# A change to a kernel

A Trainium2 kernel in raw Bass. Each change is traced through the code before it is run; then its result is given, and at the end why.

## The inputs

From the reference program:

~~~python
D_MODEL = 1024
BATCH = 1
SEQ = 256
DEPTH = 1
HEAD_DIM = 64
RWKV_HEADS = 6
RWKV_W = RWKV_HEADS * HEAD_DIM
D_DECAY_LORA = 64
D_AAA_LORA = 64
D_GATE_LORA = 128
RWKV_SPLITS = (RWKV_W, RWKV_W, RWKV_W, D_DECAY_LORA, D_AAA_LORA, D_GATE_LORA)
RWKV_COLS = sum(RWKV_SPLITS)
GN_EPS = 64e-5
NSA_Q_HEADS = 6
NSA_KV_GROUPS = 2
NSA_Q_PER_KV = NSA_Q_HEADS // NSA_KV_GROUPS
NSA_W = NSA_Q_HEADS * HEAD_DIM
NSA_KV_W = NSA_KV_GROUPS * HEAD_DIM
NSA_N_BRANCH = 3
NSA_SPLITS = (NSA_W,) + (NSA_KV_W,) * 6 + (NSA_Q_HEADS * NSA_N_BRANCH,)
NSA_COLS = sum(NSA_SPLITS)
CMP_LEN = 32
CMP_STRIDE = 16
CMP_HIDDEN = 128
SEL_LEN = 64
SEL_TOPK = 16
WINDOW = 512
Q_BLOCK = 64
FORCED_BONUS = 1e3
NEG_INF = -1e30
S5_GROUPS = 16
S5_CH = 16
S5_W = S5_GROUPS * S5_CH
S5_STATE = 64
DT_MIN = 0.001
DT_MAX = 0.1
D_MIX = RWKV_W + NSA_W + S5_W
N_IN = RWKV_COLS + NSA_COLS + S5_W
D_FF = 2816
CONV_W = 3
PLE_DIM = 256
NORM_EPS = 1e-6
DEPTH_2 = 2
N_POOL_LAYERS = DEPTH_2 // 2
ATTN_BLOCK = 128
def setup_inputs(seed=0):
    out = dict(first_inputs(seed))
    for name, value in second_inputs(seed + 1).items():
        if name != "x":
            out[name + "_2"] = value
    return out
def setup_inputs(seed=0):
    import zlib
    import numpy as np
    out = dict(_drawn_inputs(seed))
    spreads = {}
    factors = {'post_mix_norm': 3.738,
     'pre_ffn_norm': 3.498,
     'post_ffn_norm': 4.765,
     'rw_k_k': 7.73,
     'rw_k_a': 4.228,
     'rw_gn_w': 4.828,
     'rw_gn_b': 4.522,
     'cmp_pe_k': 64.0,
     'cmp_pe_v': 8.0,
     's5_lam_re': 64.0,
     's5_lam_im': 25.6,
     's5_log_dt': 26.544,
     's5_b_re': 36.896,
     's5_b_im': 35.752,
     's5_c_re': 36.808,
     's5_c_im': 36.28,
     'conv_b': 3.578,
     'ple_norm': 8.0,
     'ada_b_2': 3.27,
     'norm1_g_2': 7.089,
     'norm2_g_2': 4.892,
     'pool_scale_2': 3.654,
     'kv_norm_g_2': 8.0,
     'kv_ada_b_2': 8.0,
     'ffn_conv_b_2': 8.0}
    for name, (base, spread) in spreads.items():
        noise = np.random.default_rng([zlib.crc32(name.encode()), seed]).standard_normal(out[name].shape)
        drawn = base * np.exp(spread * noise) if base else spread * noise
        out[name] = __import__('jax').numpy.asarray(drawn.astype(out[name].dtype))
    for name, factor in factors.items():
        out[name] = (out[name] * factor).astype(out[name].dtype)
    return out
~~~

## The kernel

This version passes the check below. Parts that the changes do not touch are left out, as marked.

~~~python
import math
from contextlib import ExitStack
import concourse.bass as bass
from concourse import mybir
F32 = mybir.dt.float32
F32R = mybir.dt.float32r
ALU = mybir.AluOpType
ACT = mybir.ActivationFunctionType
AX = mybir.AxisListType
P = 128
T = 256
D = 1024
KT = D // P
FF = 2816
FT = FF // P
HD = 64
BANKS = 8
# ... lines 18 to 23 left out
GN_EPS = 64e-5
MAGIC = 12582912.0
RW_TILES = 11
# ... lines 27 to 41 left out
class Ledger:
    def __init__(self, eng, own):
        self.eng, self.own, self.count, self.open = eng, own, {}, {}
    def emit(self, ins, signal=None, value=None):
        signal = signal or self.own
        ins.then_inc(signal, 1)
        self.count[signal.name] = value or self.count.get(signal.name, 0) + 1
        self.open[signal.name] = (signal, self.count[signal.name])
    def settle(self):
        for signal, value in self.open.values():
            self.eng.wait_ge(signal, value)
        self.open = {}
def two_block_kernel(nc, a, out):
    ctx = ExitStack()
    with ctx:
        sems = {}
        def sem(name):
            if name not in sems:
                sems[name] = ctx.enter_context(nc.semaphore(name))
            return sems[name]
        def sb(name, cols, rows=P):
            return ctx.enter_context(nc.sbuf_tensor(name, [rows, cols], F32))
        def shaped(flat, *dims):
            names = "abcdef"[:len(dims)]
            return flat.rearrange(f"p ({' '.join(names)}) -> p {' '.join(names)}", **dict(zip(names, dims)))
        ident = sb("ident", P)
        ones_mean = sb("ones_mean", P)
        head_ones = sb("head_ones", P)
        head_mean = sb("head_mean", P)
# ... lines 71 to 88 left out
        drv = sb("drv", 32)
        cond = sb("cond", KT)
        mod = sb("mod", 112)
# ... lines 92 to 98 stand in the diff
                if off:
                    brief.enter_context(nc.sbuf_tensor(name + "_offset", [P, off], F32))
                flat = brief.enter_context(nc.sbuf_tensor(name, [P, math.prod(dims)], dtype))
# ... lines 102 to 104 left out
        hn = place("hn", HN, F32, KT, T)
        hn_lo = place("hn_lo", HN, F32R, KT, T)
        hn_hi = place("hn_hi", HN + KT * T, F32R, KT, T)
# ... lines 108 to 116 left out
        banks = ctx.enter_context(nc.psum_tensor("banks", [P, BANKS, 512], F32))
# ... lines 118 to 120 left out
        zs = at(0, RW_TILES, T)
# ... lines 122 to 159 left out
        W = [at(M0 + 768 * i, 3, T) for i in range(12)]
# ... lines 161 to 174 left out
        eT_lo = parts("eT_lo", 8192, KT, T)
        assert 13312 + FT * T <= HI0
        ct = at(5632, 2, 2, T)
        eT = at(8192, KT, T)
        sqb, yb, eb = eT, at(10240, KT, T), at(0, KT, T)
# ... lines 180 to 186 left out
        hn2 = at(14400, KT, T)
        hn2_lo, hn2_hi = parts("hn2_lo", 14400, KT, T), parts("hn2_hi", 16448, KT, T)
# ... lines 189 to 229 left out
        def col(name, i=0):
            return par[:, row0[name] + i:row0[name] + i + 1]
        def cols(name, n, i=0):
# ... lines 233 to 239 stand in the diff
        def kmaj(w, c0, c1, k0=0, k1=KT):
            return w.rearrange("(k p) n -> p k n", p=P)[:, k0:k1, c0:c1]
        def k256(w, i, k0=0, k1=KT):
# ... lines 243 to 291 left out
        def chunk_view(key):
# ... lines 293 to 297 left out
            return [shaped(flat, *chunk_src[key][0].shape[1:])]
        job_no = {}
        psum_ready = sem("psum_ready")
# ... lines 301 to 308 stand in the diff
            while k < n:
                m = min(n - k, P - (r + k) % P)
                pieces.append((r + k, m, src[k:k + m, :]))
# ... lines 312 to 327 left out
            return KEEP[3] if i == 9 else TM[i]
        @block.tensor
# ... lines 330 to 339 stand in the diff
                if key not in chunk_no:
                    slot = len(chunk_no) % SLOTS
# ... lines 342 to 353 left out
                if key in split or key in early:
                    k, n = KT if key in early else chunk_src[key][0].shape[1], 0
                    n = chunk_flat(key)[0].shape[1] // k
                    return [shaped(part, k, n) for part in chunk_flat(key)[1:]]
                return chunk_view(key)
            def copied(job):
# ... lines 360 to 367 stand in the diff
                    n, m = src.shape[0], src.shape[1]
                    last = nc.tensor.transpose(b[0:m, off:off + n], src, ident[0:n, 0:n])
# ... lines 370 to 400 left out
            def first_tiles(rnd, jobs, x, ks=tuple(range(KT))):
                low, high = x
                todo = []
# ... lines 404 to 413 stand in the diff
                    for n, k in enumerate(ks):
                        if t == 0:
                            pe.wait_ge(sem("x_split"), KT * (rnd + 1) + n + 1)
                        last = mm(b, w_hi[:, k, :], low[:, k, :], start=False, stop=(n == KT - 1))
# ... lines 418 to 431 stand in the diff
                    split_tile(*tiles[7], x)
                    return
                b = opened(tiles[7][0])
# ... lines 435 to 447 stand in the diff
            ada_open = []
            def ada_columns():
# ... lines 450 to 476 left out
            mean_square(0, hn)
# ... lines 478 to 483 stand in the diff
            pe.wait_ge(sem("later_in"), later_total)
# ... lines 485 to 757 left out
                copied(("ol", s))
# ... lines 759 to 768 stand in the diff
                copied(("glu", i))
# ... lines 770 to 773 left out
            def ffn(f, first, ms):
# ... lines 775 to 778 left out
                for m in range(4):
                    outs = [opened(("down", f, 2 * m + i)) for i in range(2)]
                    if m == 3:
                        current_job = current[0]
                        b_ms = opened(("ms", ms[0]))
# ... lines 784 to 790 stand in the diff
                        for i in range(2):
# ... lines 792 to 799 left out
                        if c < 2:
                            last.then_inc(sem("down_used"), 1)
# ... lines 802 to 815 stand in the diff
                w = chunk(("pgrp", 0))[0]
# ... lines 817 to 823 left out
            def projections(c):
# ... lines 825 to 838 left out
                if c == 0:
                    pe.wait_ge(sem("x_split"), KT * 9)
# ... lines 841 to 900 left out
            projection(8, "dw", "do", (hn_lo, hn_hi), (8, hn2))
            ffn(2, 9, (9, hn))
            for s in range(2):
# ... lines 904 to 916 stand in the diff
                eng.dma_start(stage[r % P:r % P + m, r // P, :], src).then_inc(signal, 16)
# ... lines 918 to 932 left out
        def _(sp):
# ... lines 934 to 953 left out
        def _(pool):
# ... lines 955 to 1048 left out
            def low_parts(keys):
                for key in keys:
                    raw, low, high = chunk_flat(key)
# ... lines 1052 to 1066 left out
        def _(dve):
            led = Ledger(dve, sem("dve_own"))
            v = nc.vector
            take0 = taker(dve)
# ... lines 1071 to 1077 left out
            def take(job):
                modulation_before(job)
                return take0(job)
            def placed(job):
                modulation_before(job)
                dve.wait_ge(*freed(job))
            def tt(o, x, y, op, signal=None, value=None):
                led.emit(v.tensor_tensor(o, x, y, op), signal, value)
            def ts(o, x, s1, op0, s2=None, op1=ALU.bypass, signal=None, value=None):
                led.emit(v.tensor_scalar(o, x, s1, s2, op0, op1) if s2 is not None else
                         v.tensor_scalar(o, x, s1, None, op0), signal, value)
            def stt(o, x, s, y, op0, op1, signal=None, value=None):
                led.emit(v.scalar_tensor_tensor(out=o, in0=x, scalar=s, in1=y, op0=op0, op1=op1), signal, value)
            def copy(o, x, signal=None, value=None):
                led.emit(v.tensor_copy(o, x), signal, value)
            def rec(o, x, signal=None):
                led.emit(v.reciprocal(o, x), signal)
            settle = led.settle
            MUL, ADD, SUB = ALU.mult, ALU.add, ALU.subtract
            def low_part(n, low, x, high):
                dve.wait_ge(sem("x_high"), KT + n + 1)
# ... lines 1099 to 1108 stand in the diff
            def early_low(c):
                raw, low, high = chunk_flat(early[c])
# ... lines 1111 to 1124 stand in the diff
            ts(drv[:, 11:14], cols("w0", 3), 0.5, MUL)
            ts(drv[:, 14:17], cols("a0", 3), 0.5, MUL)
            ts(drv[:, 17:20], cols("k_a", 3), -1.0, MUL, 1.0, ADD, signal=sem("derived"))
            dve.wait_ge(sem("later_in"), later_total)
            copy(shaped(dt_wide[0:8, :], 2, HD), dt_rows[0:8, :].unsqueeze(2).broadcast_to([8, 2, HD]), sem("dt_spread"))
# ... lines 1130 to 1136 left out
            ts(cond_wide[:, :, :], cond[:, :].unsqueeze(2).broadcast_to([P, KT, 32]), 0.5, MUL, signal=sem("cond_ready"))
# ... lines 1138 to 1438 left out
            for s in range(2):
                placed(("ol", s))
# ... lines 1441 to 1468 stand in the diff
                def product(j):
                    u = j % 2
# ... lines 1471 to 1474 left out
                def act_low(j):
                    tt(act_lo[:, j, :], act[:, j, :], act_hi[:, j, :].bitcast(F32), SUB, sem("act_split"))
# ... lines 1477 to 1498 left out
                act_low(FT - 1)
                if f:
# ... lines 1501 to 1519 stand in the diff
                stt(gsc[:, 8 * n:8 * n + 8], mod[:, c0:c0 + 8], 1.0, gn, ADD, MUL, sem("gains"))
# ... lines 1521 to 1528 left out
            for br in (1, 2):
                m = bdist[:, br, :, :]
                ts(m, m.bitcast(mybir.dt.int32), 1.0, ALU.min, FAR, MUL)
# ... lines 1532 to 1552 stand in the diff
                src = pu[:, 2 * gq:2 * gq + 2, :]
                for l in range(gq + 1):
                    sh, o = 2 ** l, pw[:, l % 2]
# ... lines 1556 to 1559 left out
                tt(src, src, inv_count[:, gq, :].unsqueeze(1).broadcast_to([P, 2, T]), MUL)
                settle()
                for i in range(2):
# ... lines 1563 to 1581 stand in the diff
                nk = P * (s + 1)
                if i >= 2:
                    dve.wait_ge(psum_ready, job_no["dp", i - 2, s] + 1)
# ... lines 1585 to 1594 left out
            def dil_out(i):
                hh, s, u = i // 2, i % 2, i % 2
                if s:
                    b = take(("dp", i, 1))
                    if i >= 2:
                        dve.wait_ge(psum_ready, job_no["dy", i - 2] + 1)
# ... lines 1601 to 1605 left out
                ts(dotok[:, s, HD * hh:HD * hh + HD], b[:, 0:HD], dst[:, i % 4, 2:3], MUL,
                   signal=freed(("dy", i))[0], value=freed(("dy", i))[1])
            dil_bias(0)
            for i in range(32):
                if i < 31:
# ... lines 1611 to 1629 stand in the diff
        @block.scalar
        def _(act_):
            led = Ledger(act_, sem("act_own"))
            take0 = taker(act_)
            sum_jobs = sorted((n, job) for job, n in job_no.items() if job[0] == "ada")
            settle = led.settle
            def af(o, x, func=ACT.Identity, signal=None, value=None, **k):
                led.emit(nc.scalar.activation(o, x, func, **k), signal, value)
            def sums_before(job):
                while sum_jobs and sum_jobs[0][0] < job_no[job]:
                    aj = sum_jobs.pop(0)[1]
                    b = take0(aj)
                    if aj[1] >= 2:
                        act_.wait_ge(psum_ready, job_no["adc", aj[1] - 2] + 1)
# ... lines 1644 to 1647 left out
            def reach(job):
                sums_before(job)
                while high_done[0] < len(split_order):
                    n = high_done[0]
                    key = split_order[n]
                    before = [split_order[n - HI_SLOTS]] if n >= HI_SLOTS else []
                    earlier = before + chunk_order[max(0, chunk_no[key] - SLOTS):max(0, chunk_no[key] - SLOTS + 1)]
                    if any(used_at[x] >= job_no[job] for x in earlier) or job_no[job] <= job_no["ol", 1]:
                        break
                    if n == 0:
                        act_.wait_ge(psum_ready, job_no["ol", 1] + 1)
                    for x in before:
                        act_.wait_ge(*chunk_used[x])
                    act_.wait_ge(*chunk_landed[key])
                    raw, _, high = chunk_flat(key)
                    af(high, raw, ACT.Identity, sem("hi_ready"))
                    high_done[0] += 1
            def take(job):
                reach(job)
                return take0(job)
            def gone(job):
                reach(job)
                act_.wait_ge(*freed(job))
            def high_part(x_hi, x, **k):
                af(x_hi, x, ACT.Identity, sem("x_high"), **k)
            act_.wait_ge(sem("stage_clear"), 2)
            stage_rows(act_, soon[1::2], sem("soon_in"))
            def sqrt_table():
                settle()
# ... lines 1677 to 1689 stand in the diff
                    act_.wait_ge(*chunk_used[early[c - 2]])
                act_.wait_ge(*chunk_landed[early[c]])
                raw, _, high = chunk_flat(early[c])
                af(high, raw, ACT.Identity, sem("early_hi"))
            stage_rows(act_, later[1::2], sem("later_in"))
            act_.dma_start(dt_rows[0:8, :], a["s5_log_dt"].rearrange("l (j g) -> (l j) g", g=2)).then_inc(sem("later_in"), 16)
# ... lines 1696 to 1704 stand in the diff
            act_.wait_ge(sem("s5_lr"), 1)
            af(s5v[:, 2, :], s5v[:, 1, :], ACT.Exp)
            act_.wait_ge(sem("s5_angle"), 1)
            af(s5v[:, 7, :], s5v[:, 5, :], ACT.Sin, sem("theta_ready"))
            af(s5v[:, 8, :], s5v[:, 6, :], ACT.Sin, sem("theta_ready"))
            act_.wait_ge(sem("derived"), 1)
            def rw(i):
                b = take(("rw", i))
                af(zs[:, i, :], b[:, 0:T], ACT.Identity, sem("shift_own"), scale=omm(i))
# ... lines 1714 to 1732 left out
            jobs = [(rw, i) for i in range(11)] + [(q_, i) for i in range(3)]
# ... lines 1734 to 1760 left out
            def nsa_exp(i):
# ... lines 1762 to 1765 left out
                for br in range(2):
                    af(nsc[:, u, br, 0:nk], nsc[:, u, br, 0:nk], ACT.Exp, sem("nsa_probs") if br else None,
                       bias=nst[:, i % 4, 0, br:br + 1], accum_out=nst[:, i % 4, 1, br:br + 1])
# ... lines 1769 to 1776 left out
            for i in range(12):
# ... lines 1778 to 1806 left out
                elif i == 8:
                    reach(("kks", 2))
                    act_.wait_ge(sem("kk_rec"), 1)
                    af(W[5], W[5], ACT.Sqrt, sem("kk_root"))
# ... lines 1811 to 1817 left out
            for s in range(2):
# ... lines 1819 to 1830 left out
                af(zs[:, 0:3, s * P:s * P + P], shaped(b[:, 0:384], 3, P), ACT.Identity, *freed(("ol", s)))
            for c in range(3):
# ... lines 1833 to 1858 stand in the diff
                parts = ("ug", "uu") if f == 0 else ("ug",)
                def own(j):
                    for x, nm in enumerate(parts):
                        b = take((nm, f, j))
                        if j >= 2:
                            act_.wait_ge(*((sem("act_ready"), j - 1) if f == 0 else freed(("uu", f, j - 2))))
                        w, bc = W0 + 2 * n + 22 * x + j, B0 + 22 * x + j
                        af(ct[:, j % 2, x, :], b[:, 0:T], ACT.Identity, sem("conv_own"), scale=par[:, w:w + 1],
                           bias=par[:, bc:bc + 1])
                def gated(j):
                    act_.wait_ge(*freed(("ug", f, j)))
                    t = ct[:, j % 2, 0, :]
                    af(t, t, ACT.Gelu_apprx_tanh if f == 0 else ACT.Silu, sem("gate_act"))
                for j in range(FT):
                    own(j)
                    if j:
                        gated(j - 1)
                gated(FT - 1)
            out_squares([("out", m) for m in range(8)], yb)
# ... lines 1878 to 1915 stand in the diff
                    for i in range(2):
                        b = take(("dk", c, br, i))
                        yield af(dk[:, u, 2 * br + i, :], b[:, 0:T], ACT.Identity, *freed(("dk", c, br, i)))
# ... lines 1919 to 1922 left out
                for br in range(3):
                    for i in range(2):
                        b = take(("dq", c, br, i))
                        yield af(dq[:, u, 2 * br + i, :], b[:, 0:T], ACT.Identity, *freed(("dq", c, br, i)),
                                 scale=0.125)
            for _ in projected(0):
                pass
            def dil_exp(i):
# ... lines 1931 to 1933 left out
                act_.wait_ge(sem("dil_max"), i + 1)
                af(dsc[:, u, 0:n], dsc[:, u, 0:n], ACT.Exp, sem("dil_probs"), bias=dst[:, i % 4, 0:1],
                   accum_out=dst[:, i % 4, 1:2])
            dil_exp(0)
            for i in range(32):
                b = take(("dp", i, 0))
                if i >= 2:
                    act_.wait_ge(psum_ready, job_no["dy", i - 2] + 1)
# ... lines 1942 to 1946 left out
                for _ in range(proj_share(i)):
                    next(coming, None)
            for j in range(4):
# ... lines 1950 to 1959 stand in the diff
            for s in range(2):
                b = take(("fin", 2 * s + 1))
                af(outt[:, s, 512:1024], b, ACT.Identity, *freed(("fin", 2 * s + 1)))
# ... lines 1963 to 1984 left out
~~~

## The check

Each version is built for the chip and then run in the instruction-level simulator with its race detector on. The run must end, and the outputs must be finite and agree with the reference within bounds. A version can fail by a data race, a semaphore race, a deadlock, NaN or inf, wrong values, a read of memory that it has not written, or a refusal by the build. The simulator fills memory that was never written with NaN and refuses most reads of bytes that still belong to an earlier tile.

## Change 1, to the kernel above

~~~diff
--- before.py
+++ after.py
@@ -92,7 +92,8 @@
         gsc = sb("gsc", 40)
         pT = shaped(sb("pT", 2 * T), 2, T)
         h = shaped(sb("h", KT * T), KT, T)
-        rs = shaped(sb("rs", 3 * T), 3, T)
+        rs = sb("rs", 16)
+        gn_small = shaped(sb("gn_small", 24), 2, 3, 2, 2)
         HN, ARENA0, ARENA = SLOTS * SLOT, SLOTS * SLOT + 2 * KT * T, 27520
         def place(name, off, dtype, *dims):
             with ExitStack() as brief:
@@ -233,7 +234,7 @@
             return par[:, row0[name] + i:row0[name] + i + n]
         omm, hw0, ha0, omka = (lambda i: drv[:, i:i + 1]), (lambda i: drv[:, 11 + i:12 + i]), \
             (lambda i: drv[:, 14 + i:15 + i]), (lambda i: drv[:, 17 + i:18 + i])
-        eps_col = drv[:, 20:21]
+        eps_col, gn_eps_col = drv[:, 20:21], drv[:, 22:23]
         def mc(layer, which, i):
             j = 48 * layer + 8 * which + i
             return mod[:, j:j + 1]
@@ -301,8 +302,30 @@
         bank_free = [sem(f"bank_free{b}") for b in range(BANKS)]
         def bank_of(job):
             return banks[:, job_no[job] % BANKS, :]
+        free_rank = {}
+        def given_back(job):
+            if job[0] in ("wd", "xs"):
+                i = job[1]
+                if i in (1, 3):
+                    return (sem("h_ready"), KT) if i == 1 else (sem("x_split"), KT * 4)
+                if i == 4:
+                    return sem("eb_scaled"), KT
+                if i == 9:
+                    return sem("hn_ready"), KT
+                if i == 7:
+                    return sem("x_split"), KT * (9 if job[0] == "wd" else 8)
+                return sem("x_split"), KT * {0: 1, 2: 3, 5: 5, 6: 7, 8: 11}[i]
+            if job[0] == "pg":
+                return sem("h_ready"), 2 * KT + job[1] + 1
+            if job[0] == "pp":
+                return sem("x_split"), KT * 5 + job[1] + 1
+            if job[0] == "dt":
+                return sem("x_split"), KT * 9 + 2 * job[1] + 2
+            if job[0] == "gw":
+                return sem("x_split"), KT + 6 + job[1]
+            return None
         def freed(job):
-            return bank_free[job_no[job] % BANKS], job_no[job] // BANKS + 1
+            return given_back(job) or (bank_free[job_no[job] % BANKS], free_rank[job])
         pieces = []
         for name, src in vecs:
             r, n, k = row0[name], src.shape[0], 0
@@ -330,10 +353,15 @@
         def _(pe):
             landed_count = [0] * SLOTS
             current = [None]
+            job_list, ranks = [], [0] * BANKS
             def opened(job):
                 n = job_no[job] = len(job_no)
+                job_list.append(job)
                 if n >= BANKS:
-                    pe.wait_ge(bank_free[n % BANKS], n // BANKS)
+                    pe.wait_ge(*freed(job_list[n - BANKS]))
+                if not given_back(job):
+                    ranks[n % BANKS] += 1
+                    free_rank[job] = ranks[n % BANKS]
                 current[0] = job
                 return banks[:, n % BANKS, :]
             def chunk(key):
@@ -360,8 +388,8 @@
                 pe.wait_ge(*freed(job))
             def mm(o, l, r, start=True, stop=True, **k):
                 return nc.tensor.matmul(o, l, r, start=start, stop=stop, **k)
-            def close(ins):
-                ins.then_inc(psum_ready, 1)
+            def close(ins, jobs=1):
+                ins.then_inc(psum_ready, jobs)
             def turn(job, pieces):
                 b, off = opened(job), 0
                 for src in pieces:
@@ -404,10 +432,9 @@
                 for job, key, c0 in jobs:
                     b = opened(job)[:, 0:T]
                     todo.append((b, [v[:, :, c0:c0 + P] for v in chunk(key)]))
-                for t, (b, (w_lo, w_hi)) in enumerate(todo):
-                    for n, k in enumerate(ks):
-                        if t == 0:
-                            pe.wait_ge(sem("x_high"), KT * (rnd + 1) + n + 1)
+                for n, k in enumerate(ks):
+                    pe.wait_ge(sem("x_high"), KT * (rnd + 1) + n + 1)
+                    for b, (w_lo, w_hi) in todo:
                         mm(b, w_hi[:, k, :], high[:, k, :], start=(n == 0), stop=False)
                         mm(b, w_lo[:, k, :], high[:, k, :], start=False, stop=False)
                 for t, (b, (_, w_hi)) in enumerate(todo):
@@ -418,14 +445,26 @@
                     close(last)
             def mean_square_of(i, b, sq, ks):
                 for k in ks:
-                    if k % 2 == 0:
-                        pe.wait_ge(sem("squares"), 4 * i + k // 2 + 1)
-                    last = mm(b[:, 0:T], ones_mean[:, :], sq[:, k, :], start=(k == 0), stop=(k == KT - 1))
+                    if k % 2 == 0 or k == KT - 1:
+                        pe.wait_ge(sem("squares"), 5 * i + (1, 1, 2, 2, 3, 3, 4, 5)[k])
+                    for s in range(2):
+                        last = mm(b[:, s:s + 1], sq[:, k, s * P:s * P + P], ones_mean[:, 0:1],
+                                  start=(k == s == 0), stop=(k == KT - 1), skip_group_check=True)
                 if ks[-1] == KT - 1:
                     close(last)
-            def projection(rnd, name, key, x, ms=None, ks=tuple(range(KT))):
+            def spread(i, scratch=True):
+                for x in range(3 if scratch else 0):
+                    opened(("xs", i, x))
+                b = opened(("wd", i))
+                pe.wait_ge(sem("rs_small"), i + 1)
+                for s in range(2):
+                    last = mm(b[:, s * P:s * P + P], rs[:, 2 + s:3 + s].broadcast_to([P, P]), ident[:, :])
+                close(last, 4 if scratch else 1)
+            def projection(rnd, name, key, x, ms=None, ks=tuple(range(KT)), then=None):
                 tiles = [((name, m), (key, m // 2), 128 * (m % 2)) for m in range(8)]
                 first_tiles(rnd, tiles[:4], x, ks)
+                if then:
+                    then()
                 for t in tiles[4:7]:
                     split_tile(*t, x)
                 if ms is None:
@@ -435,13 +474,14 @@
                 current_job = current[0]
                 b_ms = opened(("ms", ms[0]))
                 current[0] = current_job
-                mean_square_of(ms[0], b_ms, ms[1], (0, 1, 2, 3))
+                mean_square_of(ms[0], b_ms, ms[1], (0, 1, 2, 3, 4, 5))
                 w = chunk(tiles[7][1])
                 for k in range(KT):
                     last = three_passes(b[:, 0:T], [v[:, k, 128:256] for v in w], [v[:, k, :] for v in x],
                                         k == 0, k == KT - 1)
                 close(last)
-                mean_square_of(ms[0], b_ms, ms[1], (4, 5, 6, 7))
+                mean_square_of(ms[0], b_ms, ms[1], (6, 7))
+                spread(ms[0])
             def mean_square(i, sq):
                 mean_square_of(i, opened(("ms", i)), sq, tuple(range(KT)))
             ada_left = list(range(28))
@@ -478,6 +518,7 @@
             pe.wait_ge(sem("stage_clear"), 2)
             pe.wait_ge(sem("soon_in"), soon_total)
             turn(("par", 0), [stage[:, i, :] for i in range(3)])
+            spread(0)
             xz = (hn_lo, hn_hi)
             zt = [(("rw", i) if i < 11 else ("q", i - 11), ("in", i // 2), 128 * (i % 2)) for i in range(14)]
             first_tiles(-1, zt[:2], xz)
@@ -759,10 +800,21 @@
             for c in range(3):
                 b = opened(("gm", c))
                 close(mm(b[:, 0:T], head_mean[:, :], zs[:, c, :]))
+            b = opened(("gv",))
             for c in range(3):
                 pe.wait_ge(sem("gn_sq"), c + 1)
-                b = opened(("gv", c))
-                close(mm(b[:, 0:T], head_mean[:, :], zs[:, 3 + c, :]))
+                for s in range(2):
+                    o = 2 * (2 * c + s)
+                    last = mm(b[:, o:o + 2], zs[:, 3 + c, s * P:s * P + P], head_mean[:, 0::HD])
+            close(last)
+            pe.wait_ge(sem("gn_rec"), 1)
+            for c in range(3):
+                b = opened(("gw", c))
+                for s in range(2):
+                    for p in range(2):
+                        last = mm(b[p * HD:p * HD + HD, s * P:s * P + P],
+                                  gn_small[:, 1, c, s, p:p + 1].broadcast_to([P, HD]), ident[:, :])
+                close(last)
             ada(28)
             ada_columns()
             for i in range(2):
@@ -784,7 +836,7 @@
                         current[0] = current_job
                     for c in range(3):
                         if m == 3 and c:
-                            mean_square_of(ms[0], b_ms, ms[1], (2 * c - 2, 2 * c - 1))
+                            mean_square_of(ms[0], b_ms, ms[1], (0, 1, 2, 3) if c == 1 else (4, 5))
                         key = ("down", f, m, c)
                         w = chunk(key)
                         n = chunk_src[key][0].shape[1]
@@ -802,14 +854,17 @@
                             down_used[0] += 1
                             chunk_used[key] = (sem("down_used"), down_used[0])
                             used_at[key] = job_no["down", f, 2 * m] - 0.5
-                mean_square_of(ms[0], b_ms, ms[1], (4, 5, 6, 7))
+                mean_square_of(ms[0], b_ms, ms[1], (6, 7))
+                spread(ms[0], f < 2)
             mean_square(2, hn)
+            spread(2)
             ffn(0, 1, (3, sqb))
             for m in range(8):
                 tile(("pl", m), ("ple", 0), 128 * m, pT, kts=2)
             mean_square(4, sqb)
-            projection(2, "pg", "pleg", (hn_lo, hn_hi))
+            projection(2, "pg", "pleg", (hn_lo, hn_hi), then=lambda: spread(4, False))
             mean_square(5, hn)
+            spread(5)
             projection(3, "pi", "pin", (hn_lo, hn_hi))
             for m in range(8):
                 b = opened(("pp", m))
@@ -904,13 +959,18 @@
                 for f in range(2):
                     for k in range(4):
                         if s == 0:
-                            pe.wait_ge(sem("hn_ready"), 16 + 4 * f + k + 1)
+                            pe.wait_ge(sem("hn_ready"), 4 * f + k + 1)
                     turn(("fin", 2 * s + f), [hn[:, 4 * f + k, s * P:s * P + P] for k in range(4)])
         def taker(eng):
             def take(job):
                 eng.wait_ge(psum_ready, job_no[job] + 1)
                 return bank_of(job)
             return take
+        def norm_slots(i):
+            if ("xs", i, 0) not in job_no:
+                return []
+            return [bank_of(("xs", i, x))[:, 0:T] for x in range(3)]
+        second_slot = [bank_of(("wd", 7))[:, T:2 * T]]
         SMALL = 16 * 13
         def stage_rows(eng, some, signal):
             for r, m, src in some:
@@ -1099,10 +1159,32 @@
                 tt(low, x, high.bitcast(F32), SUB, sem("x_split"))
             led.emit(v.memset(stage[:, :, :], 0.0), sem("stage_clear"))
             led.emit(v.memset(eps_col, EPS), sem("stage_clear"))
+            led.emit(v.memset(gn_eps_col, GN_EPS))
+            def own_done(n):
+                dve.wait_ge(sem("dve_own"), n)
             def norm_scale(i):
                 placed(("ms", i))
-                rec(rs[:, 1, :], rs[:, 0, :])
-                settle()
+                rec(rs[:, 2:4], rs[:, 0:2], sem("rs_small"))
+                return take(("wd", i))[:, 0:T], norm_slots(i)
+            def scaled_parts(i, gain, rnd, high, low, signal, shift=None, slots=None):
+                wide, x = slots or norm_scale(i)
+                n = len(x)
+                for step in range(KT + n - 1):
+                    if step < KT:
+                        k = step
+                        if k >= n:
+                            dve.wait_ge(sem("x_split"), KT * (rnd + 1) + k - n + 1)
+                        stt(x[k % n], h[:, k, :], gain(k), wide, MUL, MUL, signal)
+                    if step >= n - 1:
+                        k = step - n + 1
+                        y = x[k % n]
+                        dve.wait_ge(sem("x_high"), KT * (rnd + 1) + k + 1)
+                        if shift is None:
+                            tt(low[:, k, :], y, high[:, k, :].bitcast(F32), SUB, sem("x_split"))
+                        else:
+                            stt(low[:, k, :], y, mod[:, shift + k:shift + k + 1], high[:, k, :].bitcast(F32), ADD, SUB,
+                                sem("x_split"))
+                return wide, x
             for j in range(4):
                 b = take(("xT", j))
                 copy(h[:, 2 * j:2 * j + 2, :], shaped(b, 2, T), *freed(("xT", j)))
@@ -1111,14 +1193,13 @@
                 dve.wait_ge(sem("early_hi"), c + 1)
                 tt(low, raw, high.bitcast(F32), SUB, sem("early_lo"))
             early_low(0)
-            norm_scale(0)
+            placed(("ms", 0))
+            rec(rs[:, 2:4], rs[:, 0:2], sem("rs_small"))
             b = take(("par", 0))
             copy(par[:, 0:384], b[:, 0:384], *freed(("par", 0)))
             settle()
-            for k in range(KT):
-                stt(hn[:, k, :], h[:, k, :], col("pre_mix", k), rs[:, 1, :], MUL, MUL, sem("hn_ready"))
-            for k in range(KT):
-                low_part(k - KT, hn_lo[:, k, :], hn[:, k, :], hn_hi[:, k, :])
+            scaled_parts(0, lambda k: col("pre_mix", k), -1, hn_hi, hn_lo, sem("x_scaled"),
+                         slots=(take(("wd", 0))[:, 0:T], norm_slots(0)))
             early_low(1)
             settle()
             ts(drv[:, 0:11], cols("mu", 11), -1.0, MUL, 1.0, ADD)
@@ -1441,28 +1522,46 @@
             for c in range(3):
                 b = take(("gm", c))
                 tt(zs[:, c, :], zs[:, c, :], b[:, 0:T], SUB, *freed(("gm", c)))
+            placed(("gv",))
+            rec(gn_small[:, 1], gn_small[:, 0], sem("gn_rec"))
+            gw = [take(("gw", c))[:, 0:T] for c in range(3)]
             for c in range(3):
-                b = take(("gv", c))
-                ts(zs[:, 6 + c, :], b[:, 0:T], GN_EPS, ADD, signal=freed(("gv", c))[0], value=freed(("gv", c))[1])
-                settle()
-                rec(zs[:, 6 + c, :], zs[:, 6 + c, :], sem("gn_rec"))
+                stt(gw[c], zs[:, c, :], col("gn_w", c), gw[c], MUL, MUL)
+            settle()
             for c in range(3):
-                dve.wait_ge(sem("gn_root"), c + 1)
-                stt(zs[:, c, :], zs[:, c, :], col("gn_w", c), zs[:, 6 + c, :], MUL, MUL)
-                settle()
-                stt(zs[:, c, :], zs[:, c, :], col("gn_b", c), W[11][:, c, :], ADD, ADD)
-                settle()
-                tt(hn[:, c, :], zs[:, c, :], W[10][:, c, :], MUL, sem("mix_rw"))
+                stt(gw[c], gw[c], col("gn_b", c), W[11][:, c, :], ADD, ADD)
+            settle()
             for c in range(3):
-                low_part(5 + c, hn_lo[:, c, :], hn[:, c, :], hn_hi[:, c, :])
+                tt(gw[c], gw[c], W[10][:, c, :], MUL, sem("mix_rw"))
+            for c in range(3):
+                low_part(5 + c, hn_lo[:, c, :], gw[c], hn_hi[:, c, :])
             def add_normed(i, gain, y):
-                norm_scale(i)
+                wide, x = norm_scale(i)
+                scaled = []
+                for k in range(KT + 1):
+                    if k < KT:
+                        if k >= 3:
+                            dve.wait_ge(sem("h_ready"), k - 2)
+                        stt(x[k % 3], y[:, k, :], col(gain, k), wide, MUL, MUL)
+                        scaled.append(led.count["dve_own"])
+                    if k:
+                        own_done(scaled[k - 1])
+                        tt(h[:, k - 1, :], h[:, k - 1, :], x[(k - 1) % 3], ADD, sem("h_ready"))
+            def add_normed_split(i, gain, y, rnd, high, low):
+                wide, x = norm_scale(i)
+                scaled = []
                 for k in range(KT + 2):
-                    settle()
                     if k < KT:
-                        stt(y[:, k, :], y[:, k, :], col(gain, k), rs[:, 1, :], MUL, MUL)
+                        if k >= 3:
+                            dve.wait_ge(sem("x_split"), KT * (rnd + 1) + k - 2)
+                        stt(x[k % 3], y[:, k, :], col(gain, k), wide, MUL, MUL)
+                        scaled.append(led.count["dve_own"])
+                    if 1 <= k <= KT:
+                        own_done(scaled[k - 1])
+                        tt(x[(k - 1) % 3], h[:, k - 1, :], x[(k - 1) % 3], ADD, sem("h_ready"))
                     if k >= 2:
-                        tt(h[:, k - 2, :], h[:, k - 2, :], y[:, k - 2, :], ADD, sem("h_ready"))
+                        dve.wait_ge(sem("h_copied"), k - 1)
+                        tt(low[:, k - 2, :], x[(k - 2) % 3], high[:, k - 2, :].bitcast(F32), SUB, sem("x_split"))
             def ffn(f):
                 W0, B0, n = (row0["conv_w"], row0["conv_b"], 44) if f == 0 else \
                     (row0["fconv_w"] + 66 * (f - 1), row0["fconv_b"] + 22 * (f - 1), 22)
@@ -1501,19 +1600,10 @@
                     for m in range(8):
                         b = take(("down", f, m))
                         stt(h[:, m, :], b[:, 0:T], mc(f - 1, 5, m), h[:, m, :], MUL, ADD, *freed(("down", f, m)))
-            def modulated(n, rnd, x, low, high, shift):
-                for k in range(KT):
-                    stt(x[:, k, :], h[:, k, :], gsc[:, 8 * n + k:8 * n + k + 1], rs[:, 1, :], MUL, MUL, sem("x_scaled"))
-                for k in range(KT):
-                    dve.wait_ge(sem("x_high"), KT * (rnd + 1) + k + 1)
-                    stt(low[:, k, :], x[:, k, :], mod[:, shift + k:shift + k + 1], high[:, k, :].bitcast(F32), ADD, SUB,
-                        sem("x_split"))
+            def modulated(i, n, rnd, low, high, shift, **k):
+                return scaled_parts(i, lambda k: gsc[:, 8 * n + k:8 * n + k + 1], rnd, high, low, sem("x_scaled"), shift, **k)
             add_normed(1, "post_mix", yb)
-            norm_scale(2)
-            for k in range(KT):
-                stt(hn[:, k, :], h[:, k, :], col("pre_ffn", k), rs[:, 1, :], MUL, MUL, sem("hn_ready"))
-            for k in range(KT):
-                low_part(8 + k, hn_lo[:, k, :], hn[:, k, :], hn_hi[:, k, :])
+            scaled_parts(2, lambda k: col("pre_ffn", k), 1, hn_hi, hn_lo, sem("x_scaled"))
             for n, (l, sc, gn) in enumerate(((0, 1, cols("norm1", 8)), (0, 4, cols("norm2", 8)), (2, 1, cols("kv_norm", 8)),
                                              (1, 1, cols("norm1", 8, 8)), (1, 4, cols("norm2", 8, 8)))):
                 c0 = 48 * l + 8 * sc
@@ -1532,21 +1622,26 @@
             settle()
             for br in (1, 2):
                 tt(bdist[:, br, :, :], bdist[:, br, :, :], dist[:, :, :], ALU.max)
-            add_normed(3, "post_ffn", yb)
+            add_normed_split(3, "post_ffn", yb, 2, hn_hi, hn_lo)
+            placed(("ms", 4))
+            rec(rs[:, 2:4], rs[:, 0:2], sem("rs_small"))
+            wide = take(("wd", 4))[:, 0:T]
             for k in range(KT):
-                low_part(16 + k, hn_lo[:, k, :], h[:, k, :], hn_hi[:, k, :])
-            norm_scale(4)
-            for k in range(KT):
-                stt(eb[:, k, :], eb[:, k, :], col("ple_norm", k), rs[:, 1, :], MUL, MUL)
-            settle()
-            for m in range(8):
-                placed(("pg", m))
-                stt(yb[:, m, :], yb[:, m, :], 1.0, eb[:, m, :], ADD, MUL)
-            settle()
-            for m in range(8):
-                stt(h[:, m, :], yb[:, m, :], 0.5, h[:, m, :], MUL, ADD, sem("h_ready"))
-            norm_scale(5)
-            modulated(0, 3, hn, hn_lo, hn_hi, 0)
+                stt(eb[:, k, :], eb[:, k, :], col("ple_norm", k), wide, MUL, MUL, sem("eb_scaled"))
+            dve.wait_ge(sem("h_copied"), KT)
+            settle()
+            gated = []
+            for m in range(KT + 1):
+                if m < KT:
+                    dve.wait_ge(sem("pg_act"), m + 1)
+                    g = bank_of(("pg", m))[:, 0:T]
+                    stt(g, g, 1.0, eb[:, m, :], ADD, MUL)
+                    gated.append((g, led.count["dve_own"]))
+                if m:
+                    g, n = gated[m - 1]
+                    own_done(n)
+                    stt(h[:, m - 1, :], g, 0.5, h[:, m - 1, :], MUL, ADD, sem("h_ready"))
+            modulated(5, 0, 3, hn_lo, hn_hi, 0)
             for gq in range(4):
                 for i in range(2):
                     placed(("pi", 2 * gq + i))
@@ -1563,19 +1658,17 @@
                     tt(pu[:, 2 * gq + i, :], src[:, i, :], pu[:, 2 * gq + i, :], SUB, sem("pooled"))
                 settle()
             for m in range(8):
-                placed(("pp", m))
-                low_part(32 + m, eT_lo[:, m, :], eT[:, m, :], hn_hi[:, m, :])
+                dve.wait_ge(sem("pp_scaled"), m + 1)
+                low_part(32 + m, eT_lo[:, m, :], bank_of(("pp", m))[:, T:2 * T], hn_hi[:, m, :])
             for m in range(8):
                 b = take(("po", m))
                 stt(h[:, m, :], b[:, 0:T], mc(0, 2, m), h[:, m, :], MUL, ADD, *freed(("po", m)))
             settle()
-            norm_scale(6)
-            modulated(1, 5, hn, hn_lo, hn_hi, 24)
+            modulated(6, 1, 5, hn_lo, hn_hi, 24)
             ffn(1)
             settle()
-            norm_scale(7)
-            modulated(2, 6, hn, hn_lo, hn_hi, 96)
-            modulated(3, 7, hn2, hn2_lo, hn2_hi, 48)
+            wide, _ = modulated(7, 2, 6, hn_lo, hn_hi, 96)
+            modulated(7, 3, 7, hn2_lo, hn2_hi, 48, slots=(wide, second_slot))
             slopes48 = dilated_slopes(48)
             def dil_bias(i):
                 hh, s, u = i // 2, i % 2, i % 2
@@ -1611,19 +1704,18 @@
                     dil_bias(i + 1)
                 dil_out(i)
             for m in range(8):
-                placed(("dt", m // 2))
-                low_part(64 + m, hn_lo[:, m, :], hn[:, m, :], hn_hi[:, m, :])
+                dve.wait_ge(sem("x_high"), KT * 9 + m // 2 * 2 + 2)
+                low_part(64 + m, hn_lo[:, m, :], take(("dt", m // 2))[:, (m % 2) * T:(m % 2) * T + T], hn_hi[:, m, :])
             for m in range(8):
                 b = take(("dw", m))
                 stt(h[:, m, :], b[:, 0:T], mc(1, 2, m), h[:, m, :], MUL, ADD, *freed(("dw", m)))
             settle()
-            norm_scale(8)
-            modulated(4, 9, hn, hn_lo, hn_hi, 72)
+            modulated(8, 4, 9, hn_lo, hn_hi, 72)
             ffn(2)
             settle()
-            norm_scale(9)
+            wide, _ = norm_scale(9)
             for k in range(KT):
-                stt(hn[:, k, :], h[:, k, :], col("final", k), rs[:, 1, :], MUL, MUL, sem("hn_ready"))
+                stt(hn[:, k, :], h[:, k, :], col("final", k), wide, MUL, MUL, sem("hn_ready"))
             for s in range(2):
                 b = take(("fin", 2 * s))
                 copy(outt[:, s, 0:512], b, *freed(("fin", 2 * s)))
@@ -1677,13 +1769,18 @@
                 af(drv[:, 21:22], eps_col, ACT.Sqrt)
             def squares(dst_, after):
                 sqrt_table()
-                for f in range(4):
-                    after(2 * f)
-                    after(2 * f + 1)
-                    af(dst_[:, 2 * f:2 * f + 2, :], h[:, 2 * f:2 * f + 2, :], ACT.Square, sem("squares"))
+                for k0, k1 in ((0, 2), (2, 4), (4, 6), (6, 7), (7, 8)):
+                    for k in range(k0, k1):
+                        after(k)
+                    af(dst_[:, k0:k1, :], h[:, k0:k1, :], ACT.Square, sem("squares"))
             def root(i):
-                b = take(("ms", i))
-                af(rs[:, 0, :], b[:, 0:T], ACT.Sqrt, *freed(("ms", i)), bias=eps_col)
+                b = take0(("ms", i))
+                af(rs[:, 0:2], b[:, 0:2], ACT.Sqrt, *freed(("ms", i)), bias=eps_col)
+            def high_parts(i, n, high, bias=lambda k: None, slots=None):
+                x = slots or norm_slots(i)
+                for k in range(KT):
+                    act_.wait_ge(sem("x_scaled"), KT * n + k + 1)
+                    high_part(high[:, k, :], x[k % len(x)], **({} if bias(k) is None else {"bias": bias(k)}))
             squares(hn, lambda k: act_.wait_ge(*freed(("xT", k // 2))))
             def early_high(c):
                 if c >= 2:
@@ -1696,9 +1793,7 @@
             early_high(0)
             early_high(1)
             root(0)
-            for k in range(KT):
-                act_.wait_ge(sem("hn_ready"), k + 1)
-                high_part(hn_hi[:, k, :], hn[:, k, :])
+            high_parts(0, 0, hn_hi)
             af(cond[:, :], cols("c", 8), ACT.Tanh, sem("cond_tanh"), scale=0.5)
             act_.wait_ge(*freed(("par", 1)))
             af(s5v[:, 0, :], cols("log_dt", 8), ACT.Exp, sem("s5_dt"))
@@ -1833,26 +1928,23 @@
                 reach(("gm", c))
                 act_.wait_ge(*freed(("gm", c)))
                 af(zs[:, 3 + c, :], zs[:, c, :], ACT.Square, sem("gn_sq"))
-            reach(("gv", 2))
-            for c in range(3):
-                act_.wait_ge(sem("gn_rec"), c + 1)
-                af(zs[:, 6 + c, :], zs[:, 6 + c, :], ACT.Sqrt, sem("gn_root"))
-            reach(("gv", 2))
+            sqrt_table()
+            b = take0(("gv",))
+            af(gn_small[:, 0].rearrange("p a b c -> p (a b c)"), b[:, 0:12], ACT.Sqrt, *freed(("gv",)), bias=gn_eps_col)
+            reach(("gw", 2))
             for c in range(3):
                 act_.wait_ge(sem("mix_rw"), c + 1)
-                high_part(hn_hi[:, c, :], hn[:, c, :])
+                high_part(hn_hi[:, c, :], bank_of(("gw", c))[:, 0:T])
             def out_squares(jobs, y):
                 sqrt_table()
                 for k, job in enumerate(jobs):
                     b = take(job)
-                    af(sqb[:, k, :], b[:, 0:T], ACT.Square, sem("squares") if k % 2 else None)
+                    af(sqb[:, k, :], b[:, 0:T], ACT.Square, sem("squares") if k % 2 or k == 6 else None)
                     af(y[:, k, :], b[:, 0:T], ACT.Identity, *freed(job))
             def h_at(n):
                 return lambda k: act_.wait_ge(sem("h_ready"), 8 * n + k + 1)
-            def modulate(n, high, x, sh):
-                for k in range(KT):
-                    act_.wait_ge(sem("x_scaled"), 8 * n + k + 1)
-                    high_part(high[:, k, :], x[:, k, :], bias=mod[:, sh + k:sh + k + 1])
+            def modulate(i, n, high, sh, slots=None):
+                high_parts(i, n, high, lambda k: mod[:, sh + k:sh + k + 1], slots)
             def ffn(f):
                 W0, B0, n = (row0["conv_w"], row0["conv_b"], 44) if f == 0 else \
                     (row0["fconv_w"] + 66 * (f - 1), row0["fconv_b"] + 22 * (f - 1), 22)
@@ -1878,38 +1970,38 @@
             root(1)
             squares(hn, h_at(0))
             root(2)
-            for k in range(KT):
-                act_.wait_ge(sem("hn_ready"), 8 + k + 1)
-                high_part(hn_hi[:, k, :], hn[:, k, :])
+            high_parts(2, 1, hn_hi)
             ffn(0)
             out_squares([("down", 0, m) for m in range(8)], yb)
             root(3)
+            x = norm_slots(3)
             for k in range(KT):
                 act_.wait_ge(sem("h_ready"), 8 + k + 1)
-                high_part(hn_hi[:, k, :], h[:, k, :])
+                high_part(hn_hi[:, k, :], x[k % 3])
+                af(h[:, k, :], x[k % 3], ACT.Identity, sem("h_copied"))
             out_squares([("pl", m) for m in range(8)], eb)
             root(4)
             for m in range(8):
                 b = take(("pg", m))
-                af(yb[:, m, :], b[:, 0:T], ACT.Tanh, *freed(("pg", m)), scale=0.5)
+                af(b[:, 0:T], b[:, 0:T], ACT.Tanh, sem("pg_act"), scale=0.5)
             squares(hn, h_at(2))
             root(5)
-            modulate(0, hn_hi, hn, 0)
+            modulate(5, 2, hn_hi, 0)
             for m in range(8):
                 b = take(("pi", m))
                 af(pu[:, m, :], b[:, 0:T], ACT.Identity, *freed(("pi", m)))
             for m in range(8):
                 b = take(("pp", m))
                 high_part(hn_hi[:, m, :], b[:, 0:T], scale=col("pool_scale", m))
-                af(eT[:, m, :], b[:, 0:T], ACT.Identity, *freed(("pp", m)), scale=col("pool_scale", m))
+                af(b[:, T:2 * T], b[:, 0:T], ACT.Identity, sem("pp_scaled"), scale=col("pool_scale", m))
             squares(hn, lambda k: gone(("po", k)))
             root(6)
-            modulate(1, hn_hi, hn, 24)
+            modulate(6, 3, hn_hi, 24)
             ffn(1)
             squares(hn, lambda k: gone(("down", 1, k)))
             root(7)
-            modulate(2, hn_hi, hn, 96)
-            modulate(3, hn2_hi, hn2, 48)
+            modulate(7, 4, hn_hi, 96)
+            modulate(7, 5, hn2_hi, 48, second_slot)
             def projected(c):
                 u = c % 2
                 for br in range(3):
@@ -1950,10 +2042,9 @@
                 b = take(("dt", j))
                 for k in range(2):
                     high_part(hn_hi[:, 2 * j + k, :], b[:, k * T:k * T + T])
-                af(hn[:, 2 * j:2 * j + 2, :], shaped(b, 2, T), ACT.Identity, *freed(("dt", j)))
             squares(hn2, lambda k: gone(("dw", k)))
             root(8)
-            modulate(4, hn_hi, hn, 72)
+            modulate(8, 6, hn_hi, 72)
             ffn(2)
             squares(hn, lambda k: gone(("down", 2, k)))
             root(9)
~~~

### Trace

1. Hunks in order.
- `rs` shrinks from 3*T to 16 columns; `gn_small` (24) is new. `gn_eps_col` is `drv[:, 22:23]`.
- `given_back` and `free_rank` replace the bank-release rule. `opened` waits on the job eight back. `close` takes a count.
- `first_tiles` becomes k-outer. `mean_square_of` yields two columns. `spread` adds jobs `xs` and `wd`. `projection` gains `then`.
- The group norm gets jobs `gv` and `gw`. ffn passes `spread(ms[0], f < 2)`. The `hn_ready` waits lose 16.
- DVE: `scaled_parts`, `add_normed`, `add_normed_split`, the PSUM gate, and the pp and dt lows.
- ACT: five square signals, a narrow `root`, `high_parts`, in-place tanh, `h_copied`, `pp_scaled`.

2. Mean squares. The stationary operand is `sq[:, k, s*P:s*P+P]`, the moving one `ones_mean[:, 0:1]`, the output column s with tokens on partitions. Only k=0, s=0 has start. The Trainium skill's PSUM page says this clears the whole bank in the written quadrants and sets bits only for the written columns. So column 1 at k=0 overwrites and later k values add. Signals: `squares` issues five activations. `out_squares` signals at k=1,3,5,6,7, also five. The waits 5i+(1,1,2,2,3,3,4,5) at k=0,2,4,6,7 match both.

3. Does a square wait precede its own producer? In `projection`, k up to 5 is waited on before tile 7 closes; that third signal needs tiles 0..5, and seven are closed. In ffn m=3, k up to 5 needs down 0..5, closed by m=2. No cycle.

4. `spread`: stationary `rs[:, 2+s]` broadcast, moving `ident`; output[m,n]=rs[n] at columns s*P. The second start clears bits only, and nothing accumulates. `close(last, 4)` advances psum_ready for xs×3 and wd, all opened consecutively after `ms` closed. For i=4 the count is 1, after pg0..3 closed. Counts stay aligned with job numbers.

5. Return values. x_split totals: round -1 gives 8, round 0 16, round 1 24, split round 32, round 3 40, pp 48, round 5 56, rounds 6 and 7 64 and 72, dt 80, round 9 88. The table has i=0:8, 2:24, 3:32, 5:40, 6:56, 7:64 (xs) and 72 (wd), 8:88. pp m is 41+m, dt j is 74+2j, gw c is 14+c, which is `low_part(5 + c)` at 8+5+c+1. h_ready: i=1 at 8, pg m at 17+m. All match. `hn_ready` now has only the final eight in the printed code, matching 4f+k+1.

6. x_scaled: rounds 0,1 then modulated 5,6,7,7,8 give n=0..6; ACT passes 0,1,2,3,4,5,6. Equal.

7. Slot ring, n=3. Step 0 scales k=0; step 2 issues low 0; step 3 waits for round base+1, already issued. Step 7 waits for low 4, issued at step 6. Step 9 does low 7. With `second_slot`, n=1: step k waits for low k-1, issued in the preceding step. ACT reads follow x_scaled, low follows x_high, so each reuse is ordered behind both readers.

8. Bank collisions? The three xs slots are three jobs, hence three banks, and wide is a fourth. `second_slot` shares wd 7's bank: DVE writes, waits on x_high while ACT reads, then reads; DVE and ACT never overlap. For dt, DVE waits on `KT * 9 + m // 2 * 2 + 2`, so both ACT reads of that bank have ended. pp waits on `pp_scaled`; pg waits on `pg_act`. gw c is left by DVE at mix_rw and re-entered after x_high.

9. Operand rule: at most one PSUM tensor input per VectorE instruction. scale: h or y with wide. `tt(x, h, x)`: one. gw: zs with gw, then gw with W[11], then gw with W[10]. Gate: g with eb, then g with h. Lows: PSUM with an SBUF high. None has two. All PSUM writes by DVE and ACT are fp32.

10. `add_normed_split`. At k=3 it waits on x_split 25; low 0 was issued at k=2. `own_done` orders the scale before the add. The low waits on h_copied only, though the high part signals x_high. ACT issues the high first; its queue is strict FIFO, and the kept code already relies on the last signal of a run (`derived` for three drv writes). The h copy follows h_ready, and the later gate waits on `h_copied` 8.

11. Gate cycle? Jobs: ms4=a, pg0..3=a+1..a+4, wd4=a+5, pg4..7=a+6..a+9, ms5=a+10. pg7 waits on pg0, h_ready 17: DVE needs pg_act 2 and eb_scaled, which need wd4, issued after the first four tiles. ACT needs pg0, pg1 only. The wait is met. ms5 waits on pg1, wd5 on pg4; pg7's tanh needs neither.

12. hn and hn_lo share bytes. Could `squares(hn, h_at(2))` overwrite hn_lo during projection 2, now that h_ready starts early? ACT takes pg0..pg7 before the squares, so PE has read all of hn_lo. After the first, the other squares into hn follow the closed last tile that read hn_lo. Lows follow wd, hence ms, so PE has finished reading the squares.

13. rs reuse: rec i+1 follows `take(("wd", i))`, after PE's read; root i+1 follows ACT waits that lie past rec i. The three slots of i=9 are absent, and `norm_slots` returns []; only wide is used.

14. Early order: DVE issues rec 0 before the par copy, so PE's wait on rs_small 1 after par 0 is met. xs and wd need earlier banks, freed before. Lines between are left out, but no printed wait closes a cycle.

15. Group norm. `gv` columns 2(2c+s)+p match gn_small's (3,2,2). `head_mean[:, 0::HD]` takes columns 0 and 64, one per head. gw writes 64 partitions at 0 and 64, with ident moving. The epsilon column is memset by DVE long before. `gn_rec` is signalled once and waited on at 1. zs comes ordered through gm, ACT's square and gv.

16. `root` uses take0 and skips `reach`. Each preceding take or gone already reached tile 7; ms2 follows only `spread`, and all ada columns come before. Pending hi splits are reached at the next take, before its wait.

17. Weighing. No count, slot or operand disagrees. The riskiest new access is the reused PSUM slot shared by DVE and ACT, closed by `dve.wait_ge(sem("x_split"), KT * (rnd + 1) + k - n + 1)` with the x_high wait. Residual risk lies in unprinted uses of drv column 22 and the unprinted PE lines. The forecast is a pass.

Verdict before the run: it passes the check (chance of passing: 84 in 100).

### Result

The version passed the check. It also gave the right result on a Trainium2 chip.

## Why change 1 passed

A near version failed with a data race:

~~~text
PsumBankConflict: PSUM bank conflict (core 0): Activation READ(banks) and the earlier DVE READ(banks) both use PSUM bank 6, partitions 0-31, and nothing orders them: the earlier instruction is DVE instruction #14 and engine Activation is only synchronized with DVE instructions through #11.
[cut]
~~~

From that version to this one (the hunks that bear on the fault; 9 others are left out):

~~~diff
--- before.py
+++ after.py
@@ -452,11 +454,11 @@
                     close(last)
             def spread(i, scratch=True):
+                for x in range(3 if scratch else 0):
+                    opened(("xs", i, x))
                 b = opened(("wd", i))
-                for x in range(2 if scratch else 0):
-                    opened(("xs", i, x))
                 pe.wait_ge(sem("rs_small"), i + 1)
                 for s in range(2):
                     last = mm(b[:, s * P:s * P + P], rs[:, 2 + s:3 + s].broadcast_to([P, P]), ident[:, :])
-                close(last, 3 if scratch else 1)
+                close(last, 4 if scratch else 1)
             def projection(rnd, name, key, x, ms=None, ks=tuple(range(KT)), then=None):
                 tiles = [((name, m), (key, m // 2), 128 * (m % 2)) for m in range(8)]
@@ -968,6 +970,6 @@
             if ("xs", i, 0) not in job_no:
                 return []
-            b = [bank_of(("wd", i)), bank_of(("xs", i, 0)), bank_of(("xs", i, 1))]
-            return [b[(x + 1) // 2][:, (x + 1) % 2 * T:(x + 1) % 2 * T + T] for x in range(5)]
+            return [bank_of(("xs", i, x))[:, 0:T] for x in range(3)]
+        second_slot = [bank_of(("wd", 7))[:, T:2 * T]]
         SMALL = 16 * 13
         def stage_rows(eng, some, signal):
@@ -1165,14 +1167,16 @@
                 rec(rs[:, 2:4], rs[:, 0:2], sem("rs_small"))
                 return take(("wd", i))[:, 0:T], norm_slots(i)
-            def scaled_parts(i, gain, rnd, high, low, signal, shift=None, start=0, slots=None):
+            def scaled_parts(i, gain, rnd, high, low, signal, shift=None, slots=None):
                 wide, x = slots or norm_scale(i)
-                for g in range(start, start + KT + 3):
-                    k = g - start
-                    if k < KT:
-                        if g >= 5:
-                            dve.wait_ge(sem("x_split"), KT * (rnd + 1) + k - 4)
-                        stt(x[g % 5], h[:, k, :], gain(k), wide, MUL, MUL, signal)
-                    if k >= 3:
-                        k, y = k - 3, x[(g - 3) % 5]
+                n = len(x)
+                for step in range(KT + n - 1):
+                    if step < KT:
+                        k = step
+                        if k >= n:
+                            dve.wait_ge(sem("x_split"), KT * (rnd + 1) + k - n + 1)
+                        stt(x[k % n], h[:, k, :], gain(k), wide, MUL, MUL, signal)
+                    if step >= n - 1:
+                        k = step - n + 1
+                        y = x[k % n]
                         dve.wait_ge(sem("x_high"), KT * (rnd + 1) + k + 1)
                         if shift is None:
@@ -1773,9 +1777,9 @@
                 b = take0(("ms", i))
                 af(rs[:, 0:2], b[:, 0:2], ACT.Sqrt, *freed(("ms", i)), bias=eps_col)
-            def high_parts(i, n, high, bias=lambda k: None, start=0):
-                x = norm_slots(i)
+            def high_parts(i, n, high, bias=lambda k: None, slots=None):
+                x = slots or norm_slots(i)
                 for k in range(KT):
                     act_.wait_ge(sem("x_scaled"), KT * n + k + 1)
-                    high_part(high[:, k, :], x[(start + k) % 5], **({} if bias(k) is None else {"bias": bias(k)}))
+                    high_part(high[:, k, :], x[k % len(x)], **({} if bias(k) is None else {"bias": bias(k)}))
             squares(hn, lambda k: act_.wait_ge(*freed(("xT", k // 2))))
             def early_high(c):
~~~

The change could most easily have broken in the new PSUM scratch slots, where ScalarE reads one slot while VectorE scales the next and rereads the broadcast `wide`. The PSUM page gives the rule: two engines may not use one bank and quadrant at once, even for two reads.

The passing version gives each of the three `xs` slots its own job, hence its own bank: `return [bank_of(("xs", i, x))[:, 0:T] for x in range(3)]`. `wide` sits alone in the `wd` bank, except for `wd` 7.

The near version's `b[(x + 1) // 2]` put slot 0 in the upper half of the `wd` bank. After `x_scaled` for k=0, ScalarE read that half while VectorE read `wide` for later k. Its message reports this read against read in bank 6. Counting the printed VectorE instructions from 1, #11 is the k=0 scale and #14 likely the k=3 scale.

`second_slot` still shares the `wd` bank. There n=1, so each scale waits on the previous `x_split`, which follows `x_high`, and the engines alternate. For `dt`, `dve.wait_ge(sem("x_high"), KT * 9 + m // 2 * 2 + 2)` holds VectorE until both ScalarE reads of the bank are done.

The trace in hindsight. The forecast was right. Step 8 decided it: three `xs` jobs in three banks with `wide` in a fourth, plus the alternation in the shared `wd` 7 bank and the `dt` wait. Step 7 supplies the ring counts: at step 7 VectorE waits for low 4, issued at step 6. Steps 14 and 17 left doubts over unprinted PE lines and other uses of `drv` column 22; the result settles both for the checker, and the right result on the chip agrees. Step 10's reliance on `h_copied` covering the earlier `x_high` part is accepted by the checker too. The trace closed the bank question by separation without spelling out that two reads alone would collide.

To carry over. When scratch moves into PSUM and is pipelined between ScalarE and VectorE, check every bank for concurrent access, reads against reads and disjoint columns included. Each bank and quadrant that both engines use needs their accesses ordered, here by waits.
